# A change to a kernel

A Trainium2 kernel in Tile. Each change is traced through the code before it is run; then its result is given, and at the end why.

## The inputs

From the reference program:

~~~python
D_MODEL = 1024
BATCH = 1
SEQ = 512
DEPTH = 2
ATTN_HEADS = 16
ATTN_KV_HEADS = 4
ATTN_GROUP = ATTN_HEADS // ATTN_KV_HEADS
ATTN_HEAD_DIM = 64
ATTN_Q_DIM = ATTN_HEADS * ATTN_HEAD_DIM
ATTN_KV_DIM = ATTN_KV_HEADS * ATTN_HEAD_DIM
ATTN_IN_DIM = ATTN_Q_DIM + 2 * ATTN_KV_DIM
WINDOW = 128
ATTN_BLOCK = 128
ROPE_DIM = ATTN_HEAD_DIM // 4
ROPE_THETA = 500000.0
GDN_QK_HEADS = 8
GDN_V_HEADS = 16
GDN_HEAD_K = 128
GDN_HEAD_V = 128
GDN_CONV = 4
GDN_CHUNK = 64
GDN_KEY_DIM = GDN_QK_HEADS * GDN_HEAD_K
GDN_VAL_DIM = GDN_V_HEADS * GDN_HEAD_V
GDN_QKV_DIM = 2 * GDN_KEY_DIM + GDN_VAL_DIM
GDN_IN_DIM = GDN_QKV_DIM + GDN_VAL_DIM + 2 * GDN_V_HEADS
D_FF = 3 * D_MODEL
FFN_CONV = 3
N_ATTN_LAYERS = (DEPTH + 1) // 2
N_GDN_LAYERS = DEPTH // 2
EPS = 1e-6
kernel_name = "hybrid_swa_sink_gdn_convffn"
~~~

The reference program's inputs, by name, type and shape:

~~~text
x: float32 [1, 512, 1024]
positions: int32 [1, 512]
mixer_norm: float32 [2, 1024]
ffn_norm: float32 [2, 1024]
attn_w_in: float32 [1, 1024, 1536]
attn_q_gain: float32 [1, 64]
attn_k_gain: float32 [1, 64]
attn_sinks: float32 [1, 16]
attn_w_out: float32 [1, 1024, 1024]
gdn_w_in: float32 [1, 1024, 6176]
gdn_conv: float32 [1, 4, 4096]
gdn_a_log: float32 [1, 16]
gdn_dt_bias: float32 [1, 16]
gdn_norm: float32 [1, 128]
gdn_w_out: float32 [1, 2048, 1024]
ffn_w_up: float32 [2, 1024, 6144]
ffn_conv: float32 [2, 3, 3072]
ffn_conv_b: float32 [2, 3072]
ffn_w_down: float32 [2, 3072, 1024]
~~~

## The kernel

This version passes the check below. Parts that the changes do not touch are left out, as marked.

~~~python
import heapq
from contextlib import ExitStack
import numpy as np
import concourse.bass as bass
import concourse.tile as tile
from concourse import bacc, mybir
from concourse.bass_utils import run_bass_kernel_spmd
F32 = mybir.dt.float32
F32R = mybir.dt.float32r
I32 = mybir.dt.int32
AF = mybir.ActivationFunctionType
ALU = mybir.AluOpType
AX = mybir.AxisListType
P = 128
T = 512
NB = 4
D = 1024
KT = 8
EPS = 1e-6
def layout(x, positions, mixer_norm, ffn_norm, attn_w_in, attn_q_gain, attn_k_gain, attn_sinks,
           attn_w_out, gdn_w_in, gdn_conv, gdn_a_log, gdn_dt_bias, gdn_norm, gdn_w_out,
           ffn_w_up, ffn_conv, ffn_conv_b, ffn_w_down):
    c = np.ascontiguousarray
    a = {}
    a["xT"] = c(x[0].T.reshape(KT, P, T))
    a["up"] = c(ffn_w_up.reshape(2, KT, P, 2, 24, P).transpose(0, 4, 3, 2, 1, 5)).reshape(2, 24, 2, P, 1024)
    a["down"] = c(ffn_w_down.reshape(2, 3, 8, P, 8, P).transpose(0, 1, 4, 3, 2, 5)).reshape(2, 3, 8, P, 1024)
    cols = []
    cols.append(mixer_norm.reshape(2, KT, P).transpose(2, 0, 1).reshape(P, 16))
    cols.append(ffn_norm.reshape(2, KT, P).transpose(2, 0, 1).reshape(P, 16))
    cols.append(ffn_conv.reshape(2, 3, 24, P).transpose(3, 0, 2, 1).reshape(P, 144))
    cols.append(gdn_conv[0].reshape(4, 32, P).transpose(2, 1, 0).reshape(P, 128))
    cols.append(gdn_norm[0].reshape(P, 1))
    cols.append(ffn_conv_b.reshape(2, 24, P).transpose(2, 0, 1).reshape(P, 48))
    w = attn_w_in[0]
    w = np.concatenate([w[:, 1024:1280], w[:, :512], w[:, 1280:], w[:, 512:1024]], axis=1)
    a["win"] = c(w.reshape(2, 4, P, 6, 256).transpose(3, 0, 2, 1, 4)).reshape(6, 2, P, 1024)
    wo = attn_w_out[0].reshape(2, 2, 4, 64, D).transpose(0, 2, 1, 3, 4).reshape(KT, P, KT, P)
    a["wout"] = c(wo.reshape(2, 4, P, KT, P).transpose(0, 3, 2, 1, 4)).reshape(2, KT, P, 512)
    a["rows"] = c(np.concatenate([attn_q_gain[0], attn_k_gain[0], attn_sinks[0]]))
    a["pos"] = c(positions[0].reshape(NB, P).T)
    a["freq"] = (500000.0 ** (-np.arange(0, 16, 2, dtype=np.float64) / 16)).astype(np.float32)
    i, j = np.arange(P)[:, None], np.arange(2 * P)[None]
    a["band"] = np.where((i + P - j >= 0) & (i + P - j < P), 0.0, -1e30).astype(np.float32)
    a["cols"] = c(np.concatenate(cols, axis=1))
    w = gdn_w_in[0].reshape(KT, P, -1).transpose(1, 0, 2)
    a["gin"] = c(w[:, :, :6144].reshape(P, KT, 48, P).transpose(2, 0, 1, 3)).reshape(48, P, 1024)
# ... lines 48 to 55 left out
    a["sel"] = c(np.stack(sel, axis=1).astype(np.float32))
    return a
C_MIX, C_FFN, C_FCONV, C_GCONV, C_GN, C_FB, C_END = 0, 16, 32, 176, 304, 305, 353
class Builder:
    def __init__(self, tc, ctx, ins, out):
        self.tc, self.nc, self.ins, self.out = tc, tc.nc, ins, out
        pool = lambda name, bufs, **kw: ctx.enter_context(tc.tile_pool(name=name, bufs=bufs, **kw))
        self.const = pool("const", 1)
# ... lines 64 to 68 left out
        self.ps = pool("ps", 8, space=bass.MemoryType.PSUM)
        self.aux = tc.nc.sync
        self.queue, self.now, self.seq = [], 0, 0
        self.dram = pool("dram", 1, space=bass.MemoryType.DRAM)
        nc = self.nc
        self.cols = self.const.tile([P, C_END], F32, name="cols")
        self.ident = self.const.tile([P, P], F32, name="ident")
        self.ones = self.const.tile([P, 1], F32, name="ones")
        nc.vector.memset(self.ones, 1.0)
    def spawn(self, gen, delay=0):
        self.seq += 1
        heapq.heappush(self.queue, (self.now + delay, self.seq, gen))
    def pump(self, w=1):
        self.now += w
        while self.queue and self.queue[0][0] <= self.now:
            gen = heapq.heappop(self.queue)[2]
            try:
                self.spawn(gen, next(gen) or 1)
            except StopIteration:
                pass
    def until(self, done):
        while not done():
            assert self.queue
            self.pump()
    def drain(self):
        while self.queue:
            self.pump()
    def psum(self):
        return self.ps.tile([P, 512], F32, tag="ps", name="ps")
    def t2(self, dt=F32):
        return self.tmp.tile([P, T], dt, tag="t2", name="t2")
    def a2(self, dt=F32R):
        return self.big.tile([P, T], dt, tag="a2", name="a2")
    def col(self, i):
        return self.cols[:, i:i + 1]
    def weight(self, src, cols=1024, parts=1):
        nc = self.nc
        raw = self.wp.tile([P, 1024], F32, tag="raw", name="raw")
        hi = self.wp.tile([P, 1024], F32R, tag="whi", name="whi")
        lo = self.wp.tile([P, 1024], F32R, tag="wlo", name="wlo")
        w = cols // parts
        for i in range(parts):
            s = slice(i * w, (i + 1) * w)
            nc.sync.dma_start(raw[:, s], src[:, s])
            nc.scalar.copy(hi[:, s], raw[:, s])
            nc.vector.tensor_tensor(lo[:, s], raw[:, s], hi[:, s].bitcast(F32), op=ALU.subtract)
        return hi, lo
    def split(self, src, hi, lo):
        nc = self.nc
        nc.scalar.copy(hi, src)
        nc.vector.tensor_tensor(lo, src, hi.bitcast(F32), op=ALU.subtract)
    def mm3(self, ps, w, x, first, last):
        mm = self.nc.tensor.matmul
        mm(ps, w[0], x[0], start=first, stop=False)
        mm(ps, w[0], x[1], start=False, stop=False)
        mm(ps, w[1], x[0], start=False, stop=last)
    def dense(self, ps, hi, lo, x, n=KT, w=P, grain=2):
        for k in range(n):
            s = slice(k * w, (k + 1) * w)
            self.mm3(ps, (hi[:, s], lo[:, s]), x[k], k == 0, k == n - 1)
            if k % grain == grain - 1:
                self.pump(grain / 2)
    def rsqrt(self, y, x, n):
        nc = self.nc
        t = self.small.tile([P, 64], F32, tag="nt", name="nt")[:, :n]
        nc.vector.tensor_scalar(t.bitcast(I32), x.bitcast(I32), 1, None, op0=ALU.logical_shift_right)
        nc.vector.tensor_scalar(y.bitcast(I32), t.bitcast(I32), -1.0, float(0x5F3759DF), op0=ALU.mult, op1=ALU.add)
        nc.vector.tensor_scalar(x, x, -0.5, None, op0=ALU.mult)
        for _ in range(3):
            nc.vector.tensor_tensor(t, y, y, op=ALU.mult)
            nc.vector.tensor_tensor(t, t, x, op=ALU.mult)
            nc.vector.scalar_tensor_tensor(y, t, 1.5, y, op0=ALU.add, op1=ALU.mult)
    def norm_tile(self, h, m, gain):
        self.norm_square(h, m)
        self.norm_split(h, m, gain)
    def norm_square(self, h, m):
        nc = self.nc
        if m == 0:
            self.acc = self.t2()
            nc.scalar.activation(self.acc, h, AF.Square)
        else:
            sq = self.t2()
            nc.scalar.activation(sq, h, AF.Square)
            nc.vector.tensor_tensor(self.acc, self.acc, sq, op=ALU.add)
    def norm_split(self, h, m, gain):
        nc = self.nc
        if m == 0:
            self.u = []
        hi, lo = self.a2(), self.a2()
        g = self.col(gain + m)
        nc.scalar.activation(hi, h, AF.Copy, scale=g)
        nc.vector.scalar_tensor_tensor(lo, h, g, hi.bitcast(F32), op0=ALU.mult, op1=ALU.subtract)
        self.u.append((hi, lo))
    def norm_end(self, wait=2):
        nc = self.nc
# ... lines 164 to 168 left out
        v = self.small.tile([P, NB], F32, tag="rv", name="rv")
        nc.vector.tensor_scalar(v, ps[:, :NB], 1.0 / D, EPS, op0=ALU.mult, op1=ALU.add)
        r = self.small.tile([P, NB], F32, tag="rc", name="rc")
# ... lines 172 to 177 left out
        bc = self.tmp.tile([P, T], F32, tag="rbc", name="rbc", bufs=1)
        nc.scalar.copy(bc, pb)
        self.rc, self.bc = r, bc
    def normalise(self, h, m, gain):
        nc = self.nc
        t = self.t2()
        nc.vector.tensor_tensor(t, h, self.bc, op=ALU.mult)
        hi, lo = self.a2(), self.a2()
        g = self.col(gain + m)
        nc.scalar.activation(hi, t, AF.Copy, scale=g)
        nc.vector.scalar_tensor_tensor(lo, t, g, hi.bitcast(F32), op0=ALU.mult, op1=ALU.subtract)
        self.u.append((hi, lo))
    def ffn(self, l, h, after):
        nc = self.nc
        u = self.u
        for third in range(3):
            act = []
            for j in range(third * 8, third * 8 + 8):
                gu = []
                for b in range(2):
                    hi, lo = self.weight(self.ins["up"][l, j, b])
                    ps = self.psum()
                    self.dense(ps, hi, lo, u)
                    gu.append(ps)
                cw = C_FCONV + l * 72 + j * 3
                g, y = self.t2(), self.t2()
                self.until(lambda: self.bc is not None)
                nc.vector.tensor_tensor(g, gu[0], self.bc, op=ALU.mult)
                nc.scalar.activation(y, g, AF.Identity, bias=self.col(C_FB + l * 24 + j), scale=self.col(cw + 2))
# ... lines 207 to 210 left out
                nc.vector.tensor_tensor(t, gu[1], self.bc, op=ALU.mult)
                nc.vector.tensor_tensor(t, t, y, op=ALU.mult)
                hi, lo = self.a2(), self.a2()
                self.split(t, hi, lo)
                act.append((hi, lo))
            for m in range(KT):
                hi, lo = self.weight(self.ins["down"][l, third, m])
                ps = self.psum()
                self.dense(ps, hi, lo, act)
                nc.vector.tensor_tensor(h[m], h[m], ps, op=ALU.add)
                if third == 2:
                    after(m, h[m])
    def rope(self):
        nc = self.nc
        n = NB * 8
        V = nc.vector
        new = lambda: self.ax.tile([P, n], F32, tag="ra", name="ra", bufs=10)
        pos = self.ax.tile([P, NB], I32, name="pos", bufs=1)
        nc.sync.dma_start(pos, self.ins["pos"])
        fr = self.ax.tile([P, 8], F32, name="fr", bufs=1)
        nc.sync.dma_start(fr, self.ins["freq"].partition_broadcast(P))
        pf = self.ax.tile([P, NB], F32, name="pf", bufs=1)
        V.tensor_copy(pf, pos)
        ang = new()
        V.tensor_tensor(ang.rearrange("p (t f) -> p t f", f=8), pf.unsqueeze(2).broadcast_to([P, NB, 8]),
                        fr.unsqueeze(1).broadcast_to([P, NB, 8]), op=ALU.mult)
        magic = 12582912.0
        tp = 2 * np.pi
        c1 = 6.28125
        c2 = float(np.float32(np.floor((tp - c1) * 2 ** 20) / 2 ** 20))
        c3 = float(np.float32(tp - c1 - c2))
        def nearest(x, scale):
            o = new()
            V.tensor_scalar(o, x, scale, magic, op0=ALU.mult, op1=ALU.add)
            V.tensor_scalar(o, o, -magic, None, op0=ALU.add)
            return o
        def wrap(r, k):
            for cc in (c1, c2, c3):
                V.scalar_tensor_tensor(r, k, -cc, r, op0=ALU.mult, op1=ALU.add)
        def times(a, power):
            c = float(np.remainder(2.0 ** power, tp))
            if power == 22:
                c = 2.0 ** 22 - tp * np.floor(2.0 ** 22 / tp)
            hi = np.floor(c * 512) / 512
            mid = np.floor((c - hi) * 2 ** 21) / 2 ** 21
            k = nearest(a, c / tp)
            r = new()
            V.tensor_scalar(r, a, float(hi), None, op0=ALU.mult)
            V.scalar_tensor_tensor(r, k, -c1, r, op0=ALU.mult, op1=ALU.add)
            V.scalar_tensor_tensor(r, k, -c2, r, op0=ALU.mult, op1=ALU.add)
            V.scalar_tensor_tensor(r, a, float(mid), r, op0=ALU.mult, op1=ALU.add)
            V.scalar_tensor_tensor(r, k, -c3, r, op0=ALU.mult, op1=ALU.add)
            V.scalar_tensor_tensor(r, a, float(c - hi - mid), r, op0=ALU.mult, op1=ALU.add)
            return r
        A = nearest(ang, 1.0 / 4096)
        B = new()
        V.scalar_tensor_tensor(B, A, -4096.0, ang, op0=ALU.mult, op1=ALU.add)
        a1 = nearest(A, 1.0 / 1024)
        a0 = new()
        V.scalar_tensor_tensor(a0, a1, -1024.0, A, op0=ALU.mult, op1=ALU.add)
        kB = nearest(B, 1.0 / tp)
        wrap(B, kB)
        r1, r0 = times(a1, 22), times(a0, 12)
        V.tensor_tensor(B, B, r0, op=ALU.add)
        V.tensor_tensor(B, B, r1, op=ALU.add)
        wrap(B, nearest(B, 1.0 / tp))
        C = new()
        V.tensor_scalar(C, B, float(np.pi / 2), None, op0=ALU.add)
        wrap(C, nearest(C, 1.0 / tp))
        lim = float(np.float32(3.1415925))
        self.cc = self.ax.tile([P, NB, 2, 8], F32, name="cc", bufs=1)
        self.sn = self.ax.tile([P, NB, 2, 8], F32, name="sn", bufs=1)
        V.tensor_scalar(B, B, lim, -lim, op0=ALU.min, op1=ALU.max)
        V.tensor_scalar(C, C, lim, -lim, op0=ALU.min, op1=ALU.max)
        Cv = C.rearrange("p (t f) -> p t f", f=8)
        Bv = B.rearrange("p (t f) -> p t f", f=8)
        for i in range(2):
            nc.scalar.activation(self.cc[:, :, i], Cv, AF.Sin)
        nc.scalar.activation(self.sn[:, :, 1], Bv, AF.Sin)
        V.tensor_scalar(self.sn[:, :, 0], self.sn[:, :, 1], -1.0, None, op0=ALU.mult)
    def attn_setup(self):
        nc = self.nc
        rows = self.ax.tile([P, 144], F32, name="rows", bufs=1)
        nc.sync.dma_start(rows, self.ins["rows"].partition_broadcast(P))
        self.rows = rows
        self.gcol = self.ax.tile([P, 2], F32, name="gcol", bufs=1)
        nc.vector.memset(self.gcol, 1.0)
        for i in range(2):
            for j in range(2):
                nc.sync.dma_start(self.gcol[j * 64 + 16:j * 64 + 64, i:i + 1], self.ins["rows"][i * 64 + 16:i * 64 + 64].unsqueeze(1))
        nc.vector.tensor_scalar(self.gcol[:, 0:1], self.gcol[:, 0:1], 0.125, None, op0=ALU.mult)
        self.band = self.ax.tile([P, 2 * P], F32, name="band", bufs=1)
        nc.sync.dma_start(self.band, self.ins["band"])
        self.rope()
    def qk_norm(self, pss, dst, gain):
        nc = self.nc
        V = nc.vector
        th = lambda t: t.rearrange("p (t h) -> p t h", h=4)
        ss = self.small.tile([P, 64], F32, tag="ss", name="ss")[:, :16]
        f = self.small.tile([P, 64], F32, tag="ss2", name="ss2")[:, :16]
        r2 = self.small.tile([P, NB], F32, tag="r2", name="r2")
        rt = self.rc.unsqueeze(2).broadcast_to([P, NB, 4])
        V.tensor_tensor(r2, self.rc, self.rc, op=ALU.mult)
        V.tensor_scalar(r2, r2, 1.0 / 64, None, op0=ALU.mult)
        for i in range(2):
            sq = self.t2()
            if len(pss) == 2:
                nc.scalar.activation(sq, pss[i], AF.Square)
            else:
# ... lines 320 to 322 left out
        V.tensor_tensor(th(ss), th(ss), r2.unsqueeze(2).broadcast_to([P, NB, 4]), op=ALU.mult)
        V.tensor_scalar(ss, ss, EPS, None, op0=ALU.add)
        self.rsqrt(f, ss, 16)
        V.tensor_tensor(th(f), th(f), rt, op=ALU.mult)
        g = self.rows[:, gain:gain + 16].unsqueeze(1).unsqueeze(1).broadcast_to([P, 2, 4, 16])
        for i in range(2):
            d = dst[:, i]
            w = 16 // len(pss)
            for j in range(8 // w):
                x = pss[i * (8 // w) + j][:, :w * 64]
# ... lines 333 to 335 left out
            tm = self.ax.tile([P, 2, 4, 16], F32, tag="rt", name="rt", bufs=2)
            ts = slice(2 * i, 2 * i + 2)
            cc = self.cc[:, ts].rearrange("p t i f -> p t (i f)").unsqueeze(2).broadcast_to([P, 2, 4, 16])
            s0 = self.sn[:, ts, 0].unsqueeze(2).broadcast_to([P, 2, 4, 8])
            s1 = self.sn[:, ts, 1].unsqueeze(2).broadcast_to([P, 2, 4, 8])
            V.tensor_tensor(dt[:, :, :, 0:16], dt[:, :, :, 0:16], g, op=ALU.mult)
            V.tensor_tensor(tm[:, :, :, 0:8], dt[:, :, :, 8:16], s0, op=ALU.mult)
            V.tensor_tensor(tm[:, :, :, 8:16], dt[:, :, :, 0:8], s1, op=ALU.mult)
            V.tensor_tensor(dt[:, :, :, 0:16], dt[:, :, :, 0:16], cc, op=ALU.mult)
            V.tensor_tensor(dt[:, :, :, 0:16], dt[:, :, :, 0:16], tm, op=ALU.add)
    def attn(self, h, after):
# ... lines 347 to 350 left out
        self.ax = stack.enter_context(self.tc.tile_pool(name="ax", bufs=2))
        kT = [at.tile([P, T], F32, tag="a2", name="a2") for _ in range(4)]
        v = self.ax.tile([P, NB, 256], F32, tag="v", name="v", bufs=1)
        qT, ao, ready = {}, {}, set()
        def post(c, pss):
            while self.bc is None:
                yield 0.5
            if c == 3:
                for t in range(NB):
                    nc.scalar.activation(v[:, t], pss[t // 2][:, (t % 2) * 256:(t % 2) * 256 + 256], AF.Copy, scale=self.rc[:, t:t + 1])
                ready.add("v")
                return
            qn = self.ax.tile([P, 2, 8, 64], F32, tag="qn", name="qn", bufs=2)
            self.qk_norm(pss, qn, 64 if c == 0 else 0)
            qv = qn.rearrange("p i (t h) d -> p (i t) h d", h=4)
            if c == 0:
                kd = self.ax.tile([P, NB, 4, 2, 64], F32, tag="kd", name="kd", bufs=1)
                for i in range(2):
                    (nc.scalar.copy if i else nc.vector.tensor_copy)(kd[:, :, :, i], qv)
            yield 8 if c == 0 else 6
            dst = kT if c == 0 else [at.tile([P, T], F32, tag="a2", name="a2") for _ in range(2)]
            for i, x in enumerate(dst):
                pt = self.psum()
                for t in range(NB):
                    a = kd[:, t, i] if c == 0 else qv[:, t, 2 * i:2 * i + 2]
                    nc.tensor.transpose(pt[:, t * P:(t + 1) * P], a.rearrange("p h d -> p (h d)"), self.ident)
                nc.scalar.activation(x, pt, AF.Copy, scale=self.gcol[:, (c == 0):(c == 0) + 1])
                yield 1
            if c:
                g = c - 1 if c < 3 else c - 2
                qT[g] = dst
                ready.add(g)
        def lane(i):
            sc, pT = {}, {}
            for x in range(NB + 2):
                if x >= 2:
                    while "v" not in ready:
                        yield 0.5
                    n = x - 2
                    if n == 0:
                        ao[i] = [(self.a2(), self.a2()) for _ in range(4)]
                    po = self.psum()
                    both = [pT.pop((n, j)) for j in range(2)]
                    for b in range(len(both[0])):
                        for j in range(2):
                            self.attn_values(n, 2 * i + j, both[j], v, po, b)
                    for g in range(4):
                        s = slice(n * P, (n + 1) * P)
                        hi, lo = ao[i][g]
                        self.split(po[:, g * P:(g + 1) * P], hi[:, s], lo[:, s])
                    if n == NB - 1:
                        ready.add(("o", i))
                        return
                    yield 1
                for j in range(2):
                    kv = 2 * i + j
                    if x < NB:
                        while kv not in ready:
                            yield 0.5
                        sc[x, j] = self.attn_scores(x, kv, qT[kv], kT[kv])
                        yield 0.5
                    if 1 <= x < NB + 1:
                        pT[x - 1, j] = self.attn_turn(x - 1, sc.pop((x - 1, j)))
                        yield 0.5
        def lanes():
            for i in range(2):
                yield from lane(i)
        for c in range(6):
            W = self.W0 if c == 0 else [self.weight(self.ins["win"][c, kp]) for kp in range(2)]
            pss = [self.psum() for _ in range(2 if c else NB)]
            order = [(t, k) for t in range(NB) for k in range(KT)] if c else [(t, k) for k in range(KT) for t in range(NB)]
            for i, (t, k) in enumerate(order):
                ts = slice(t * P, (t + 1) * P)
                ps = pss[t // 2][:, (t % 2) * 256:(t % 2) * 256 + 256] if c else pss[t][:, :256]
                hi, lo = W[k // 4]
                s = slice(k % 4 * 256, k % 4 * 256 + 256)
                self.mm3(ps, (u[k][0][:, ts], u[k][1][:, ts]), (hi[:, s], lo[:, s]), k == 0, k == KT - 1)
                if i % 2 == 1:
                    self.pump(0.5)
            self.spawn(post(c, pss))
            if c == 0:
                self.attn_setup()
            if c == 1:
                self.spawn(lanes())
        for i in range(2):
            self.until(lambda: ("o", i) in ready)
            for m in range(KT):
                hi, lo = self.weight(self.ins["wout"][i, m], 512)
                ps = self.psum()
                self.dense(ps, hi, lo, ao[i], 4, grain=1)
                nc.vector.tensor_tensor(h[m], h[m], ps, op=ALU.add)
                if i:
                    after(m, h[m])
        stack.close()
    def attn_scores(self, n, kv, qT, kT):
        nc = self.nc
        W = P if n == 0 else 2 * P
        k0 = 0 if n == 0 else (n - 1) * P
        sc = self.ax.tile([P, 4, 2 * P], F32, tag="sc", name="sc", bufs=4)
        mx = self.small.tile([P, 4], F32, tag="mx", name="mx")
        nm = self.small.tile([P, 4], F32, tag="nm", name="nm")
        sm = self.small.tile([P, 4], F32, tag="sm", name="sm")
        es = self.small.tile([P, 4], F32, tag="es", name="es")
        sink = self.rows[:, 128 + kv * 4:128 + kv * 4 + 4]
        pss = [self.psum(), self.psum()]
        for g in range(4):
            r = slice((g % 2) * 64, (g % 2) * 64 + 64)
            nc.tensor.matmul(pss[g % 2][:, (g // 2) * W:(g // 2) * W + W], qT[g // 2][r, n * P:(n + 1) * P],
                             kT[r, k0:k0 + W], start=True, stop=True)
        for g in range(4):
            nc.vector.tensor_tensor_reduce(sc[:, g, :W], pss[g % 2][:, (g // 2) * W:(g // 2) * W + W],
                                           self.band[:, 2 * P - W:], 1.0, sink[:, g:g + 1], ALU.add, ALU.max, mx[:, g:g + 1])
        nc.vector.tensor_scalar(nm, mx, -1.0, None, op0=ALU.mult)
        nc.vector.tensor_tensor(es, sink, mx, op=ALU.subtract)
        nc.scalar.activation(es, es, AF.Exp)
        for g in range(4):
            nc.scalar.activation(sc[:, g, :W], sc[:, g, :W], AF.Exp, bias=nm[:, g:g + 1], accum_out=sm[:, g:g + 1])
        nc.vector.tensor_tensor(sm, sm, es, op=ALU.add)
        nc.vector.reciprocal(sm, sm)
        for g in range(4):
            (nc.gpsimd if g % 2 else nc.vector).tensor_scalar(sc[:, g, :W], sc[:, g, :W], sm[:, g:g + 1], None, op0=ALU.mult)
        return sc
    def attn_turn(self, n, sc):
        nc = self.nc
        out = []
        for b in range(1 if n == 0 else 2):
            pt = self.psum()
            for g in range(4):
                nc.tensor.transpose(pt[:, g * P:(g + 1) * P], sc[:, g, b * P:(b + 1) * P], self.ident)
            pT = self.ax.tile([P, T], F32, tag="pT", name="pT", bufs=6)
            nc.scalar.copy(pT, pt)
            out.append(pT)
        return out
    def attn_values(self, n, kv, pT, v, po, b):
        j, last = kv % 2, len(pT) - 1
        blk = n - last + b
        self.nc.tensor.matmul(po[j * 64:j * 64 + 64, :], v[:, blk, kv * 64:kv * 64 + 64], pT[b], start=b == 0, stop=b == last,
                              skip_group_check=True)
    def in_tile(self, j, u):
        hi, lo = self.weight(self.ins["gin"][j])
        ps = self.psum()
        self.dense(ps, hi, lo, u, grain=1)
        return ps
    def conv(self, j, ps, dst, raw=False):
        nc = self.nc
        g = ps
        if raw:
            g = self.t2()
            nc.vector.tensor_tensor(g, ps, self.bc, op=ALU.mult)
        cw = C_GCONV + j * 4
        nc.scalar.activation(dst, g, AF.Copy, scale=self.col(cw + 3))
        for i in range(1, 4):
            nc.vector.scalar_tensor_tensor(dst[:, i:], g[:, :T - i], self.col(cw + 3 - i), dst[:, i:], op0=ALU.mult, op1=ALU.add)
        nc.scalar.activation(dst, dst, AF.Silu)
    def turn(self, src):
        pt = self.psum()
        for n in range(NB):
            s = slice(n * P, (n + 1) * P)
            self.nc.tensor.transpose(pt[:, s], src[:, s], self.ident)
        return pt
    def hub(self, name, h=16):
        return self.gx.tile([P, NB, h], F32, name=name, bufs=1)
    def gates(self, u, ready):
        nc, gx = self.nc, self.gx
        V = nc.vector
        flat = lambda t: t.rearrange("p n h -> p (n h)")
        tri = gx.tile([P, P], F32, name="tri")
        low = gx.tile([P, P], F32, name="low")
        sel = gx.tile([P, 20], F32, name="sel")
        full = gx.tile([P, P], F32, name="full")
        grow = gx.tile([P, 32], F32, name="grow")
        self.aux.dma_start(tri, self.ins["tri"])
        self.aux.dma_start(low, self.ins["low"])
        self.aux.dma_start(sel, self.ins["sel"])
        self.aux.dma_start(grow, self.ins["grow"].partition_broadcast(P))
        V.memset(full, 1.0)
        self.lowr, self.identr = gx.tile([P, P], F32R, name="lowr"), gx.tile([P, P], F32R, name="identr")
        self.selr = gx.tile([P, 16], F32R, name="selr")
        nc.scalar.copy(self.lowr, low)
        nc.scalar.copy(self.identr, self.ident)
        nc.scalar.copy(self.selr, sel[:, 4:])
        hi, lo = self.weight(self.ins["gba"], 256)
        ps = self.psum()
        for k in range(KT):
            s = slice(k * 32, (k + 1) * 32)
            self.mm3(ps[:32], (hi[:, s], lo[:, s]), u[k], k == 0, k == KT - 1)
        ba = self.t2()
# ... lines 538 to 548 left out
        V.tensor_scalar(beta, beta, 1.0, None, op0=ALU.add)
        V.reciprocal(beta, beta)
        ea = gx.tile([P, 16], F32, name="ea")
# ... lines 552 to 555 left out
        V.tensor_scalar(q, e, 2.0, None, op0=ALU.add)
        V.reciprocal(q, q)
        V.tensor_tensor(e, e, q, op=ALU.mult)
        V.tensor_tensor(s2, e, e, op=ALU.mult)
# ... lines 560 to 563 left out
        V.scalar_tensor_tensor(q, q, 1.0, e, op0=ALU.add, op1=ALU.mult)
        V.tensor_scalar(x, x, 0.0, None, op0=ALU.max)
        V.scalar_tensor_tensor(x, q, 2.0, x, op0=ALU.mult, op1=ALU.add)
# ... lines 567 to 571 left out
        both = gx.tile([P, 2, NB, 16], F32, name="both")
# ... lines 573 to 583 left out
        bt = gx.tile([P, P], F32, name="bt")
        V.tensor_copy(bt, pt[:, 0:P])
        self.rows2 = [self.a2().rearrange("p (n c) -> p n c", n=NB) for _ in range(2)]
        hi, lo = self.rows2
# ... lines 588 to 592 left out
        self.rowd = self.dram.tile([2, NB, 16, P], F32, name="rowd")
        self.aux.dma_start(self.rowd.rearrange("i n h c -> (i n h) c"), bt)
        ready.add("gates")
    def inv_norm(self, ss, name):
        r = self.hub(name, 8)
        self.nc.vector.tensor_scalar(ss, ss, EPS, None, op0=ALU.add)
        self.rsqrt(r.rearrange("p n h -> p (n h)"), ss.rearrange("p n h -> p (n h)"), 32)
        return r
    def gdn(self, h, hd, stack, after):
        nc, gx = self.nc, self.gx
        V = nc.vector
        dram = lambda nm, sh: self.dram.tile(sh, F32, name=nm)
        four = lambda t: t.rearrange("p (n c) -> p n c", n=NB)
        ready = set()
# ... lines 607 to 612 left out
        kT, qT = self.kT, self.qT = [], []
# ... lines 614 to 630 left out
        def post_v(hh, ps):
            x = self.t2()
            self.conv(16 + hh, ps, x)
            yield 7
            pt = self.turn(x)
            vb = self.t2()
            for n in range(NB):
                s = slice(n * P, (n + 1) * P)
                nc.scalar.activation(vb[:, s], pt[:, s], AF.Copy, scale=self.beta[:, n, hh:hh + 1])
            nc.scalar.dma_start(d["v"][hh // 2, :, hh % 2], four(vb))
            ready.add(("v", hh))
# ... lines 642 to 650 left out
        sp = st.enter_context(self.tc.tile_pool(name="sp", bufs=1, reuse_waits="tile"))
        sy = ExitStack()
        xp = sy.enter_context(self.tc.tile_pool(name="xp", bufs=1, side="right", reuse_waits="tile"))
        X = xp.tile([P, 2, 32, 32], F32, name="X")
# ... lines 655 to 657 left out
        def enter():
            if "systems" in ready and "rx" not in ready:
                ready.add("rx")
                st.close()
                rx = st.enter_context(self.tc.tile_pool(name="rx", bufs=2, reuse_waits="tile"))
                self.spawn(self.recur(rx, ready, outs))
# ... lines 664 to 686 left out
        def part(ps, m, W, q, ks):
            hi, lo = W
            for k in ks:
                s = slice((m % 2 * 4 + k) * P, (m % 2 * 4 + k + 1) * P)
                self.mm3(ps, (hi[:, s], lo[:, s]), outs[4 * q + k], k == 0, k == 3)
                self.pump(0.5)
        def end(ps, m, q):
            V.tensor_tensor(hp[m], hp[m], ps, op=ALU.add)
            if q == 3:
                after(m, hp[m])
        rest, r, g = "qvv" * 6, 0, 0
        while r < len(rest) or g < 12:
# ... lines 699 to 704 left out
            elif have(4 * q + 4):
# ... lines 706 to 708 left out
                W = self.weight(self.ins["gout"][q, g % 4])
# ... lines 710 to 720 left out
        for m in range(4):
            if m % 2 == 0:
                W = self.weight(self.ins["gout"][3, m // 2])
# ... lines 724 to 727 left out
        for m in range(KT):
# ... lines 729 to 731 left out
            else:
                if m % 2 == 0:
                    W = self.weight(self.ins["gout"][3, m // 2])
# ... lines 735 to 739 left out
    def decays(self, sp, X, ready):
        nc = self.nc
        V = nc.vector
# ... lines 743 to 750 left out
        V.tensor_tensor(heads(nbk), heads(self.beta), pair(rk), op=ALU.mult)
        V.tensor_scalar(nbk, nbk, -1.0, None, op0=ALU.mult)
        V.tensor_tensor(ca, nbk, self.e1, op=ALU.mult)
        V.tensor_tensor(heads(ck), heads(self.e2), pair(rk), op=ALU.mult)
# ... lines 755 to 757 left out
        bt = self.gx.tile([64, P], F32, name="bt2")
# ... lines 759 to 762 left out
        for hk in range(8):
# ... lines 764 to 767 left out
            D = sp.tile([P, 2, NB, P], F32, tag="D", name="D", bufs=2)
# ... lines 769 to 779 left out
            kd = sp.tile([P, 2, NB, P], F32, tag="kd", name="kd", bufs=2)
# ... lines 781 to 791 left out
    def solve(self, sp, X, ready):
        nc = self.nc
        V = nc.vector
# ... lines 795 to 797 left out
        bk = sp.tile([P, 2, 32], F32, name="bk")
# ... lines 799 to 805 left out
        for j in range(1, 31):
            w = 31 - j
            tm = sp.tile([P, 480], F32, name="tm")[:, :2 * j * w].rearrange("p (i s c) -> p i s c", i=2, c=w)
# ... lines 809 to 823 left out
        def rest(pro, hk):
            sets[hk] = yield from pro
# ... lines 826 to 849 left out
    def prologue(self, rx, hk, ready):
        nc = self.nc
        V = nc.vector
        d = self.d
        hs = slice(2 * hk, 2 * hk + 2)
        big = lambda nm, bufs=2: rx.tile([P, 2, NB, P], F32, tag=nm, name=nm, bufs=bufs)
        TT, D, vb, kk = big("TT"), big("D"), big("vb"), big("kk", 1)
        NT = rx.tile([P, 2, NB, 64], F32, tag="NT", name="NT", bufs=1)
        kd = rx.tile([P, 2, NB - 1, P], F32, tag="kd", name="kd", bufs=2)
        qd = rx.tile([P, NB - 1, 2, P], F32, tag="qd", name="qd", bufs=2)
        mo = self.small.tile([P, 2, NB], F32, tag="mo", name="mo")
# ... lines 861 to 890 left out
        x1 = rx.tile([P, 2, NB, 32], F32, tag="x1", name="x1", bufs=1)
        for i, (j, n) in enumerate(jn):
            for m in range(2):
                a0, a1 = slice(m * 64, m * 64 + 32), slice(m * 64 + 32, m * 64 + 64)
                nc.tensor.matmul(px[a1, i * 32:i * 32 + 32], kk[a0, j, n, a1], NT[a0, j, n, 0:32], start=True, stop=True)
        nb = self.nbk[:, :, hs].rearrange("p n j -> p j n").unsqueeze(3)
        for m in range(2):
            a1 = slice(m * 64 + 32, m * 64 + 64)
            V.tensor_tensor(x1[a1], px[a1, :256].rearrange("p (j n c) -> p j n c", j=2, n=NB),
                            nb[a1].broadcast_to([32, 2, NB, 32]), op=ALU.mult)
        yield 1.5
        pt = self.psum()
        for i, (j, n) in enumerate(jn):
            for m in range(2):
                a0, a1 = slice(m * 64, m * 64 + 32), slice(m * 64 + 32, m * 64 + 64)
                nc.tensor.matmul(pt[a0, i * 32:i * 32 + 32], x1[a1, j, n], TT[a1, j, n, a1], start=True, stop=True)
            nc.tensor.matmul(pt[32:64, i * 32:i * 32 + 32], TT[32:64, j, n, 32:64], x1[32:64, j, n], start=True, stop=True)
        view = lambda p, w: p.rearrange("p (j n c) -> p j n c", j=2, n=NB)
        nc.scalar.copy(TT[0:32, :, :, 32:64], view(pt[0:32, :256], 32))
        nc.vector.tensor_copy(NT[32:64, :, :, 0:32], view(pt[32:64, :256], 32))
        nc.scalar.copy(TT[64:96, :, :, 96:128], view(pt[64:96, :256], 32))
        yield 1
        while ("q", hk) not in ready:
            yield 0.5
        for j in range(2):
            nc.gpsimd.tensor_tensor(qd[:, :, j], self.qT[hk][:, P:].rearrange("p (n c) -> p n c", c=P), qd[:, :, j], op=ALU.mult)
        qk = self.psum()
        for n in range(NB):
            s = slice(n * P, (n + 1) * P)
            nc.tensor.matmul(qk[:, s], self.kT[hk][:, s], self.qT[hk][:, s], start=True, stop=True)
        for n in range(NB):
            V.scalar_tensor_tensor(D[:, :, n], qk[:, n * P:(n + 1) * P].unsqueeze(1).broadcast_to([P, 2, P]), self.rk[:, n, hk:hk + 1],
# ... lines 923 to 927 left out
        x2 = rx.tile([P, 2, NB, 64], F32, tag="x2", name="x2", bufs=1)
# ... lines 929 to 933 left out
        nc.scalar.copy(TT[0:64, :, :, 64:128], view(pt[0:64, :], 64))
        if not early:
            while not have_v():
                yield 0.5
            self.aux.dma_start(vb, d["v"][hk])
            yield 3
        else:
            yield 1
        return TT, D, vb, kd, qd, mo
    def chain(self, rx, hk, tiles):
        nc = self.nc
        V = nc.vector
        mm = nc.tensor.matmul
        TT, qk, vb, kd, qd, mo = tiles
        S = rx.tile([P, 2, P], F32, tag="S", name="S", bufs=2)
        o = [self.psum() for _ in range(2)]
        col = lambda j: slice(j * P, (j + 1) * P)
        both = lambda p: p[:, :2 * P].rearrange("p (j c) -> p j c", j=2)
        for n in range(NB):
            s = slice(n * P, (n + 1) * P)
            at = lambda x, j: x[:, n, 2 * hk + j:2 * hk + j + 1]
            if n:
                pk = self.psum()
                mm(pk[:, :2 * P], self.kT[hk][:, s], S.rearrange("p j c -> p (j c)"), start=True, stop=True)
                for j in range(2):
                    V.scalar_tensor_tensor(vb[:, j, n], pk[:, col(j)], at(self.ca, j), vb[:, j, n], op0=ALU.mult, op1=ALU.add)
# ... lines 960 to 963 left out
            vn = rx.tile([P, 2, P], F32, tag="vn", name="vn", bufs=2)
            for j in range(2):
                mm(pv[:, col(j)], TT[:, j, n], vb[:, j, n], start=True, stop=True)
            nc.scalar.copy(vn, both(pv))
            yield 1
            if n < NB - 1:
# ... lines 970 to 972 left out
                if n == 0:
                    nc.scalar.copy(S, both(pu))
                else:
                    for j in range(2):
# ... lines 977 to 979 left out
            if n < NB - 1:
                yield 1.5
        return o
    def epilogue(self, rx, hk, mo, o, ready, outs):
        nc = self.nc
        V = nc.vector
        four = lambda x: x.rearrange("p (n c) -> p n c", n=NB)
        z = rx.tile([P, 2, T], F32, tag="z", name="z", bufs=1)
        self.aux.dma_start(z, self.d["z"][hk].rearrange("p j n c -> p j (n c)"))
# ... lines 989 to 993 left out
        rs = self.small.tile([P, 2, NB], F32, tag="rs", name="rs")
        ep = self.small.tile([P, NB], F32, tag="ep", name="ep")
# ... lines 996 to 1001 left out
        for n in range(NB):
            s = slice(n * P, (n + 1) * P)
            nc.scalar.activation(ob[1][:, s], o[1][:, s], AF.Copy, scale=rs[:, 1, n:n + 1])
        yield 2
        while self.live + 4 > 36:
            yield 0.5
        self.live += 4
        for j in range(2):
            pt = self.turn(ob[j])
            V.scalar_tensor_tensor(z[:, j], pt, self.col(C_GN), z[:, j], op0=ALU.mult, op1=ALU.mult)
            hi, lo = self.a2(), self.a2()
            self.split(z[:, j], hi, lo)
            outs[2 * hk + j] = (hi, lo)
            ready.add(("o", 2 * hk + j))
            yield 1
    def load_h(self, stack):
        pool = stack.enter_context(self.tc.tile_pool(name="hp", bufs=1, side="right", reuse_waits="tile"))
        return [pool.tile([P, T], F32, name=f"h{m}") for m in range(KT)]
    def run(self, stages):
        nc = self.nc
        gains = {"attn": C_MIX, "ffn0": C_FFN, "gdn": C_MIX + 8, "ffn1": C_FFN + 8}
        stack = ExitStack()
        h = self.load_h(stack)
        self.first = stages[0] == "attn"
        if self.first:
            idle = self.t2(F32)
            nc.vector.memset(idle, 0.0)
            pw = self.psum()
            for _ in range(5):
                nc.tensor.matmul(pw[:, :256], idle[:, :P], idle[:, :256], start=True, stop=True)
        nc.scalar.dma_start(self.cols[:, :C_FCONV], self.ins["cols"][:, :C_FCONV])
        for m in range(KT):
            (nc.scalar if self.first and m < 2 else nc.sync).dma_start(h[m], self.ins["xT"][m])
            if self.first and m in (0, 1):
                self.W0 = (self.W0 if m else []) + [self.weight(self.ins["win"][0, m], 1024, 2)]
            if self.first:
                self.norm_split(h[m], m, gains[stages[0]])
            else:
                self.norm_tile(h[m], m, gains[stages[0]])
        nc.sync.dma_start(self.ident, self.ins["ident"])
        nc.sync.dma_start(self.cols[:, C_FCONV:], self.ins["cols"][:, C_FCONV:])
        if self.first:
            for m in range(KT):
                self.norm_square(h[m], m)
        self.spawn(self.norm_end(3), 6 if self.first else 1)
        for i, s in enumerate(stages):
            if i + 1 < len(stages):
                after = lambda m, hm: self.norm_tile(hm, m, gains[stages[i + 1]])
            else:
                after = lambda m, hm: nc.sync.dma_start(self.out[m], hm)
            if s == "gdn":
                hd = self.dram.tile([KT, P, T], F32, name="hd")
                for m in range(KT):
                    nc.sync.dma_start(hd[m], h[m])
                h = self.gdn(h, hd, stack, after)
            elif s == "attn":
                self.attn(h, after)
            else:
                self.ffn(int(s[3]), h, after)
            if i + 1 < len(stages):
                self.spawn(self.norm_end(2 if stages[i + 1] == "gdn" else 5), 1)
        stack.close()
def build(tc, ins, out, stages=("attn", "ffn0", "gdn", "ffn1")):
    with ExitStack() as ctx:
        Builder(tc, ctx, ins, out).run(stages)
def kernel(**inputs):
    arrays = layout(**{k: np.asarray(v) for k, v in inputs.items()})
    nc = bacc.Bacc("TRN2", target_bir_lowering=False, num_devices=1)
    ins = {k: nc.dram_tensor(f"in_{k}", v.shape, mybir.dt.from_np(v.dtype), kind="ExternalInput").ap()
           for k, v in arrays.items()}
    out = nc.dram_tensor("out_h", (KT, P, T), F32, kind="ExternalOutput").ap()
    with tile.TileContext(nc) as tc:
        build(tc, ins, out)
    r = run_bass_kernel_spmd(nc, [{f"in_{k}": v for k, v in arrays.items()}], core_ids=[0])
    return np.ascontiguousarray(r.results[0]["out_h"].reshape(D, T).T)[None]
~~~

## The check

Each version is built for the chip and then run in the instruction-level simulator with its race detector on. The run must end, and the outputs must be finite and agree with the reference within bounds. A version can fail by a data race, a semaphore race, a deadlock, NaN or inf, wrong values, a read of memory that it has not written, or a refusal by the build. The simulator fills memory that was never written with NaN and refuses most reads of bytes that still belong to an earlier tile. Tile gives a tile its slot at its first write; tiles of one tag take their slots in the order in which the code first writes them, while other ready work may be reordered; a deadlock over slots is found when the kernel is built. The race detector takes semaphore waits and drains, with what follows from them, as order. Queue order serves between TensorE's matmuls and transposes, except in the row-tile case below; on another engine it does not order a compute instruction's write after an earlier compute instruction's read, whatever the distance. It also counts as data races, when nothing orders them, two engines on one PSUM bank and 32-partition quadrant, reads included; two matmuls from different row tiles of one tiling mode into one bank and quadrant; and two Pool instructions in which different Q7 cores both read or both write the same 16 partitions, the cores being counted from each operand's start partition. A wait on an engine's compute instruction covers its earlier compute instructions. Most reads of SBUF or PSUM bytes last written under another tensor's name are refused, padding included.

## Change 1, to the kernel above

~~~diff
--- before.py
+++ after.py
@@ -101,7 +101,7 @@
         return self.big.tile([P, T], dt, tag="a2", name="a2")
     def col(self, i):
         return self.cols[:, i:i + 1]
-    def weight(self, src, cols=1024, parts=1):
+    def weight(self, src, cols=1024, parts=1, between=None):
         nc = self.nc
         raw = self.wp.tile([P, 1024], F32, tag="raw", name="raw")
         hi = self.wp.tile([P, 1024], F32R, tag="whi", name="whi")
@@ -112,6 +112,8 @@
             nc.sync.dma_start(raw[:, s], src[:, s])
             nc.scalar.copy(hi[:, s], raw[:, s])
             nc.vector.tensor_tensor(lo[:, s], raw[:, s], hi[:, s].bitcast(F32), op=ALU.subtract)
+            if between is not None:
+                between(i)
         return hi, lo
     def split(self, src, hi, lo):
         nc = self.nc
@@ -223,12 +225,16 @@
     def rope(self):
         nc = self.nc
         n = NB * 8
-        V = nc.vector
+        V = nc.gpsimd
         new = lambda: self.ax.tile([P, n], F32, tag="ra", name="ra", bufs=10)
+        def stt(o, x, c, y):
+            t = self.ax.tile([P, n], F32, tag="rb", name="rb", bufs=2)
+            V.tensor_scalar(t, x, c, None, op0=ALU.mult)
+            V.tensor_tensor(o, t, y, op=ALU.add)
         pos = self.ax.tile([P, NB], I32, name="pos", bufs=1)
-        nc.sync.dma_start(pos, self.ins["pos"])
+        nc.gpsimd.dma_start(pos, self.ins["pos"])
         fr = self.ax.tile([P, 8], F32, name="fr", bufs=1)
-        nc.sync.dma_start(fr, self.ins["freq"].partition_broadcast(P))
+        nc.gpsimd.dma_start(fr, self.ins["freq"].partition_broadcast(P))
         pf = self.ax.tile([P, NB], F32, name="pf", bufs=1)
         V.tensor_copy(pf, pos)
         ang = new()
@@ -246,7 +252,7 @@
             return o
         def wrap(r, k):
             for cc in (c1, c2, c3):
-                V.scalar_tensor_tensor(r, k, -cc, r, op0=ALU.mult, op1=ALU.add)
+                stt(r, k, -cc, r)
         def times(a, power):
             c = float(np.remainder(2.0 ** power, tp))
             if power == 22:
@@ -256,18 +262,18 @@
             k = nearest(a, c / tp)
             r = new()
             V.tensor_scalar(r, a, float(hi), None, op0=ALU.mult)
-            V.scalar_tensor_tensor(r, k, -c1, r, op0=ALU.mult, op1=ALU.add)
-            V.scalar_tensor_tensor(r, k, -c2, r, op0=ALU.mult, op1=ALU.add)
-            V.scalar_tensor_tensor(r, a, float(mid), r, op0=ALU.mult, op1=ALU.add)
-            V.scalar_tensor_tensor(r, k, -c3, r, op0=ALU.mult, op1=ALU.add)
-            V.scalar_tensor_tensor(r, a, float(c - hi - mid), r, op0=ALU.mult, op1=ALU.add)
+            stt(r, k, -c1, r)
+            stt(r, k, -c2, r)
+            stt(r, a, float(mid), r)
+            stt(r, k, -c3, r)
+            stt(r, a, float(c - hi - mid), r)
             return r
         A = nearest(ang, 1.0 / 4096)
         B = new()
-        V.scalar_tensor_tensor(B, A, -4096.0, ang, op0=ALU.mult, op1=ALU.add)
+        stt(B, A, -4096.0, ang)
         a1 = nearest(A, 1.0 / 1024)
         a0 = new()
-        V.scalar_tensor_tensor(a0, a1, -1024.0, A, op0=ALU.mult, op1=ALU.add)
+        stt(a0, a1, -1024.0, A)
         kB = nearest(B, 1.0 / tp)
         wrap(B, kB)
         r1, r0 = times(a1, 22), times(a0, 12)
@@ -382,39 +388,40 @@
                 ready.add(g)
         def lane(i):
             sc, pT = {}, {}
-            for x in range(NB + 2):
-                if x >= 2:
-                    while "v" not in ready:
-                        yield 0.5
-                    n = x - 2
-                    if n == 0:
-                        ao[i] = [(self.a2(), self.a2()) for _ in range(4)]
-                    po = self.psum()
-                    both = [pT.pop((n, j)) for j in range(2)]
-                    for b in range(len(both[0])):
-                        for j in range(2):
-                            self.attn_values(n, 2 * i + j, both[j], v, po, b)
-                    for g in range(4):
-                        s = slice(n * P, (n + 1) * P)
-                        hi, lo = ao[i][g]
-                        self.split(po[:, g * P:(g + 1) * P], hi[:, s], lo[:, s])
-                    if n == NB - 1:
-                        ready.add(("o", i))
-                        return
+            def score(n, j):
+                while 2 * i + j not in ready:
+                    yield 0.5
+                sc[n, j] = self.attn_scores(n, 2 * i + j, qT[2 * i + j], kT[2 * i + j])
+                yield 0.5
+            def turned(n, j):
+                pT[n, j] = self.attn_turn(n, sc.pop((n, j)))
+                yield 0.5
+            def values(n):
+                while "v" not in ready:
+                    yield 0.5
+                if n == 0:
+                    ao[i] = [(self.a2(), self.a2()) for _ in range(4)]
+                po = self.psum()
+                both = [pT.pop((n, j)) for j in range(2)]
+                for b in range(len(both[0])):
+                    for j in range(2):
+                        self.attn_values(n, 2 * i + j, both[j], v, po, b)
+                for g in range(4):
+                    s = slice(n * P, (n + 1) * P)
+                    hi, lo = ao[i][g]
+                    self.split(po[:, g * P:(g + 1) * P], hi[:, s], lo[:, s])
+                if n == NB - 1:
+                    ready.add(("o", i))
+                else:
                     yield 1
-                for j in range(2):
-                    kv = 2 * i + j
-                    if x < NB:
-                        while kv not in ready:
-                            yield 0.5
-                        sc[x, j] = self.attn_scores(x, kv, qT[kv], kT[kv])
-                        yield 0.5
-                    if 1 <= x < NB + 1:
-                        pT[x - 1, j] = self.attn_turn(x - 1, sc.pop((x - 1, j)))
-                        yield 0.5
+            S, T_, V_ = (lambda n, j: score(n, j)), (lambda n, j: turned(n, j)), values
+            for step in (S(0, 0), S(1, 0), T_(0, 0), T_(1, 0), S(0, 1), T_(0, 1), S(1, 1), V_(0), S(2, 0), T_(1, 1), S(2, 1),
+                         V_(1), T_(2, 0), S(3, 0), T_(2, 1), S(3, 1), V_(2), T_(3, 0), T_(3, 1), V_(3)):
+                yield from step
         def lanes():
             for i in range(2):
                 yield from lane(i)
+        self.attn_setup()
         for c in range(6):
             W = self.W0 if c == 0 else [self.weight(self.ins["win"][c, kp]) for kp in range(2)]
             pss = [self.psum() for _ in range(2 if c else NB)]
@@ -428,8 +435,6 @@
                 if i % 2 == 1:
                     self.pump(0.5)
             self.spawn(post(c, pss))
-            if c == 0:
-                self.attn_setup()
             if c == 1:
                 self.spawn(lanes())
         for i in range(2):
@@ -1031,13 +1036,17 @@
                 nc.tensor.matmul(pw[:, :256], idle[:, :P], idle[:, :256], start=True, stop=True)
         nc.scalar.dma_start(self.cols[:, :C_FCONV], self.ins["cols"][:, :C_FCONV])
         for m in range(KT):
-            (nc.scalar if self.first and m < 2 else nc.sync).dma_start(h[m], self.ins["xT"][m])
-            if self.first and m in (0, 1):
-                self.W0 = (self.W0 if m else []) + [self.weight(self.ins["win"][0, m], 1024, 2)]
-            if self.first:
-                self.norm_split(h[m], m, gains[stages[0]])
-            else:
+            (nc.scalar if self.first and m < 4 else nc.sync).dma_start(h[m], self.ins["xT"][m])
+            if not self.first:
                 self.norm_tile(h[m], m, gains[stages[0]])
+        if self.first:
+            G = gains[stages[0]]
+            self.W0 = [self.weight(self.ins["win"][0, 0], 1024, 2, lambda i: i == 0 and self.norm_split(h[0], 0, G))]
+            for m in (1, 2):
+                self.norm_split(h[m], m, G)
+            self.W0.append(self.weight(self.ins["win"][0, 1], 1024, 2, lambda i: self.norm_split(h[3 + i], 3 + i, G)))
+            for m in (5, 6, 7):
+                self.norm_split(h[m], m, G)
         nc.sync.dma_start(self.ident, self.ins["ident"])
         nc.sync.dma_start(self.cols[:, C_FCONV:], self.ins["cols"][:, C_FCONV:])
         if self.first:
~~~

### Trace

1. The hunks, in order.
   - `weight` gains `between`, called after each part.
   - `rope` moves to `nc.gpsimd`. `stt` splits the three-operand op in two through a new tag "rb" (bufs=2), and the `pos` and `fr` loads go to the GpSimd queue.
   - `lane` becomes an explicit step list over `sc`, `pT`, `ao`, and PSUM tag "ps".
   - `attn_setup` moves ahead of the projection loop.
   - `run` issues all `h` loads first (four on the scalar queue) and interleaves `norm_split` with the two `W0` weights.

2. `weight`: does the callback disturb the slots of raw/whi/wlo? The three tiles are created before the loop. For parts=2, w=512 and the slices are 0:512 and 512:1024. `between(i)` runs after the `lo` write of part i and calls only `norm_split`, which takes two "a2" tiles and no "wp" tile. The default None leaves other callers unchanged. `lambda i: i == 0 and ...` returns False at i=1, and the value is ignored. Closed.

3. `run`: is `self.u` still in order 0 to 7? First weight: part 0 calls `norm_split(h[0], 0, G)`, which sets `self.u = []` and appends; part 1 does nothing. Then m=1, 2. Second weight: i=0 gives m=3, i=1 gives m=4. Then 5, 6, 7. That is eight appends, ascending, so the projection's `u[k]` matches its weight rows. `W0` becomes a list of two (hi, lo) pairs, and `W[k // 4]` indexes 0 and 1.

4. Who writes what `norm_split` reads? `h[m]` is loaded by the first loop, before any split. The gain column is `self.cols[:, 0:8]`, inside `[:, :C_FCONV]`, loaded by `nc.scalar.dma_start` just before. The loads' semaphores come from Tile, which tracks each read after its write, so moving four loads to the ACT queue changes timing only. The squares still follow, reading `h`, and `self.acc` is still set at m=0. The path with `first` false still calls `norm_tile` per m after its load.

5. `attn_setup` early: does it read something not yet made? It uses `self.ax`, entered in the line before `kT`, and `self.ins`. It does not touch `self.rc`, `self.bc` or PSUM, and it never pumps. Its readers (`self.rows`, `self.cc`, `self.sn`, `self.gcol`, `self.band`) are in `post` and `attn_scores`, both emitted later. The `gcol` memset, four DMAs and scaling are unchanged and tracked.

6. GpSimd legality. The Trainium skill's GPSIMD page says this engine has no PSUM access; every `rope` operand is an "ax" tile in SBUF. `V.tensor_copy(pf, pos)` casts int32 to fp32 in an engine copy, not in a DMA. `pos` is loaded into an I32 tile, and the host array keeps its dtype through `from_np`; the previous HWDGE load could not cast, so the dtypes agree and SWDGE sees a plain copy. `fr` repeats its source, which a DMA may do. The elementwise forms are `tensor_scalar` and `tensor_tensor`, both already used on this engine in this kernel; the three-operand form is gone. Remaining `V.` lines: the `ang` product with step-0 inputs in the free dimensions, the min/max clamps, and the last `sn` scaling.

7. Pool races: can different Q7 cores meet on the same partitions? All operands, `ang`, `t`, `r`, `cc` and `sn` included, span 128 partitions from partition 0, so core k always serves 16k to 16k+15 for reads and writes alike. The pairs `t` write then read, and `r` in place, lie on the same cores and are tracked by Tile with semaphores. The overwrite of an "rb" slot by the third `stt` waits for the release of the first `t`.

8. Tag "rb": can two slots lock? Each `t` is written once, read by the next instruction, then dead, so never more than one is needed. Tag "ra" keeps its 10 slots: the allocations are ang, A, B, a1, a0, kB, k, r1, k, r0 (ten), then nearest, C, nearest. The eleventh needs `ang`, last read by the `stt` that builds `B`, emitted far earlier. No cycle. Growth of "rb" is 2 × 128 B per partition, small.

9. Numbers: does splitting the op change rounding? `stt` stores `x*c` in fp32 and then adds. The constants are short, c1 = 6.28125 and c2 cut at 2^-20, so the products that cancel are built to be exact or nearly so; a rounded product differs little from a single-instruction form whose stages are fp32 too. `stt(r, k, -cc, r)` gives k*(-cc)+r, the same sign as before. `stt(B, A, -4096.0, ang)` matches. `nearest` rounds by adding and later removing the magic number, with a stored intermediate in `o`. The clamp to ±3.1415925 remains before Sin.

10. `lane` order. `sc` keys: S(0,0), S(1,0), T(0,0), T(1,0), S(0,1), T(0,1), S(1,1), V(0), S(2,0), T(1,1), S(2,1), V(1), T(2,0), S(3,0), T(2,1), S(3,1), V(2), T(3,0), T(3,1), V(3). Each T pops a key its S set earlier, and each V(n) follows T(n,0) and T(n,1). All eight S, eight T and four V occur. The steps are generators whose bodies run only at `yield from`, so no state is read early.

11. Slots in the lane. "sc" live: after S(1,0) 2; after S(2,0) {11, 20} 2; after S(2,1) {20, 21} 2; bound 4. "pT": T(0,0) 1, T(1,0) 3, T(0,1) 4, V(0) leaves 2, T(1,1) 4, V(1) leaves 0, then 2, 4, 0, 4, 0; bound 6. Both hold.

12. Do the waits end? S(0,0) needs kv 0, added after c=1; S(0,1) needs kv 1 from c=2; V(0) needs "v" from c=3; lane 1 needs kv 2 and 3 from c=4 and 5. The posts are separate generators, so the lane's polling blocks none of them. V(3) adds ("o", i) and the loop ends; `until` sees it.

13. PSUM and "a2". The lane takes two PSUM tiles per score, at most two per turn one after another, one per V, all read in the same step by DVE or ACT, so a slot never waits on later PE work. Different heads' row tiles in a score go to `pss[g % 2]`, separate tiles, as the unchanged body writes. `ao[i]` takes eight "a2" tiles at V(0), now one step later than before, against possible `at` tiles. The depth of the "a2" pool and where `at` comes from are in left-out lines; the release of `u` comes from the projections, emitted regardless, and nothing printed makes a cycle.

14. Weighing: no fault met. The riskiest new access is the Pool chain in `stt`, writing `t` and overwriting `r` in place; partition 0 starts throughout and Tile's tracking close it. The residual doubt is slot order in hidden pool depths and unprinted space. A pass is forecast.

Verdict before the run: it passes the check (chance of passing: 88 in 100).

### Result

The version passed the check. It also gave the right result on a Trainium2 chip.

## Why change 1 passed

A near version was refused by the build:

~~~text
ValueError: I-216: Engine Pool is invalid for TensorScalarPtr instruction. Must be DVE. A scalar_tensor_tensor runs only on the Vector engine (DVE), and the compiler refuses the program. Use nc.vector.scalar_tensor_tensor
  line 1063, in run: self.attn(h, after)
  line 420, in attn: self.attn_setup()
  line 306, in attn_setup: self.rope()
  line 269, in rope: V.scalar_tensor_tensor(B, A, -4096.0, ang, op0=ALU.mult, op1=ALU.add)
~~~

From that version to this one:

~~~diff
--- before.py
+++ after.py
@@ -228,4 +228,8 @@
         V = nc.gpsimd
         new = lambda: self.ax.tile([P, n], F32, tag="ra", name="ra", bufs=10)
+        def stt(o, x, c, y):
+            t = self.ax.tile([P, n], F32, tag="rb", name="rb", bufs=2)
+            V.tensor_scalar(t, x, c, None, op0=ALU.mult)
+            V.tensor_tensor(o, t, y, op=ALU.add)
         pos = self.ax.tile([P, NB], I32, name="pos", bufs=1)
         nc.gpsimd.dma_start(pos, self.ins["pos"])
@@ -249,5 +253,5 @@
         def wrap(r, k):
             for cc in (c1, c2, c3):
-                V.scalar_tensor_tensor(r, k, -cc, r, op0=ALU.mult, op1=ALU.add)
+                stt(r, k, -cc, r)
         def times(a, power):
             c = float(np.remainder(2.0 ** power, tp))
@@ -259,16 +263,16 @@
             r = new()
             V.tensor_scalar(r, a, float(hi), None, op0=ALU.mult)
-            V.scalar_tensor_tensor(r, k, -c1, r, op0=ALU.mult, op1=ALU.add)
-            V.scalar_tensor_tensor(r, k, -c2, r, op0=ALU.mult, op1=ALU.add)
-            V.scalar_tensor_tensor(r, a, float(mid), r, op0=ALU.mult, op1=ALU.add)
-            V.scalar_tensor_tensor(r, k, -c3, r, op0=ALU.mult, op1=ALU.add)
-            V.scalar_tensor_tensor(r, a, float(c - hi - mid), r, op0=ALU.mult, op1=ALU.add)
+            stt(r, k, -c1, r)
+            stt(r, k, -c2, r)
+            stt(r, a, float(mid), r)
+            stt(r, k, -c3, r)
+            stt(r, a, float(c - hi - mid), r)
             return r
         A = nearest(ang, 1.0 / 4096)
         B = new()
-        V.scalar_tensor_tensor(B, A, -4096.0, ang, op0=ALU.mult, op1=ALU.add)
+        stt(B, A, -4096.0, ang)
         a1 = nearest(A, 1.0 / 1024)
         a0 = new()
-        V.scalar_tensor_tensor(a0, a1, -1024.0, A, op0=ALU.mult, op1=ALU.add)
+        stt(a0, a1, -1024.0, A)
         kB = nearest(B, 1.0 / tp)
         wrap(B, kB)
~~~

The place most likely to break was the move of `rope` from `V = nc.vector` to `V = nc.gpsimd`, because every `V.` line in it then has to be an instruction that Pool accepts. The old body used `V.scalar_tensor_tensor` in `wrap`, in `times`, and for `B` and `a0`. The near version kept those lines after the move, and the build stopped at the one for `B`: "Engine Pool is invalid for TensorScalarPtr instruction. Must be DVE."

The deciding rule comes from that message: a `scalar_tensor_tensor` runs only on the Vector engine.

In the passing version `stt` replaces each such line with `V.tensor_scalar(t, x, c, None, op0=ALU.mult)` and `V.tensor_tensor(o, t, y, op=ALU.add)`. Both forms build on Pool here, and the kernel already issued `tensor_scalar` there in `attn_scores` and `tensor_tensor` in `prologue`. The temporary `t` is written whole before it is read, under its own tag "rb", and no operand is in PSUM. All operands start at partition 0, so each Q7 core reads and writes its own 16 partitions.

The run on the chip was right as well, so the split arithmetic stays accurate enough there for these inputs.

The trace in hindsight. Step 6 decided it: "the three-operand form is gone", with the two remaining forms already used on this engine. It did not state the rule that the form is refused on Pool; the message supplies that. Its list of "Remaining `V.` lines" is incomplete: it leaves out the `tensor_scalar` lines of `nearest` and `times`, the two additions to `B` and the one that makes `C`, all of the same two forms.

Step 4 is false in "moving four loads to the ACT queue": `m < 2` became `m < 4`, so two of the four were there before and two moved. Its conclusion is unaffected.

Step 7 is false in "all operands, `ang`, `t`, `r`, `cc` and `sn` included": `cc` is written only by `nc.scalar.activation`, and Pool does not touch it in `rope`. The conclusion on cores is unaffected.

Step 11 is right in "V(0) leaves 2": at V(0) the live "pT" tiles are 1+2+1 = 4, and V(0) pops (0,0) and (0,1), one each. Its closing run "then 2, 4, 0, 4, 0" skips the 2 after T(3,0); the peak is 4, so its bounds stand.

Step 13 rested on left-out pool depths; the pass settles that the build finds no slot deadlock.

To carry over. When a block of instructions is moved from the Vector engine to Pool, check each instruction form for legality there; a `scalar_tensor_tensor` cannot move as it is, and here became a `tensor_scalar` and a `tensor_tensor`.
